# A change to a kernel

A Trainium2 kernel in raw Bass. Each change is traced through the code before it is run; then its result is given, and at the end why.

## The inputs

From the reference program:

~~~python
D_MODEL = 2048
BATCH = 1
SEQ = 256
DEPTH = 2
PLE_DIM = 256
EPS = 1e-6
RW_HEAD_DIM = 64
RW_WIDTH = D_MODEL // 4
RW_HEADS = RW_WIDTH // RW_HEAD_DIM
RW_DECAY_RANK = 32
RW_AAA_RANK = 32
RW_GATE_RANK = 96
RW_LN_EPS = 64e-5
RW_COLS = 3 * RW_WIDTH + RW_DECAY_RANK + RW_AAA_RANK + RW_GATE_RANK
GD_HEAD_DIM = 128
GD_WIDTH = 3 * D_MODEL // 8
GD_HEADS = GD_WIDTH // GD_HEAD_DIM
GD_CONV = 5
GD_CHUNK = 64
GD_COLS = 4 * GD_WIDTH + 4 * GD_HEADS
ML_V_DIM = 128
ML_QK_DIM = 64
ML_WIDTH = D_MODEL - RW_WIDTH - GD_WIDTH
ML_HEADS = ML_WIDTH // ML_V_DIM
ML_CHUNK = 64
ML_GATE_CAP = 15.0
ML_COLS = 2 * ML_HEADS * ML_QK_DIM + 2 * ML_WIDTH + 4 * ML_HEADS
N_IN = RW_COLS + GD_COLS + ML_COLS
D_FF = 11 * D_MODEL // 4
FFN_CONV = 3
kernel_name = "hybrid_rwkv7_gdn_mlstm_encoder"
~~~

The reference program's inputs, by name, type and shape:

~~~text
x: float32 [1, 256, 2048]
p: float32 [2, 1, 256, 256]
norm_mix: float32 [2, 2048]
w_in: float32 [2, 2048, 7120]
rw_shift_mu: float32 [2, 2, 1696]
rw_w0: float32 [2, 2, 512]
rw_w2: float32 [2, 2, 32, 512]
rw_a0: float32 [2, 2, 512]
rw_a2: float32 [2, 2, 32, 512]
rw_g2: float32 [2, 96, 512]
rw_k_k: float32 [2, 512]
rw_k_a: float32 [2, 512]
rw_r_k: float32 [2, 8, 64]
rw_ln_g: float32 [2, 512]
rw_ln_b: float32 [2, 512]
gd_conv_w: float32 [2, 5, 2304]
gd_a_log: float32 [2, 2, 6]
gd_dt_bias: float32 [2, 2, 6]
gd_norm_g: float32 [2, 128]
ml_i_bias: float32 [2, 2, 6]
ml_f_bias: float32 [2, 2, 6]
ml_norm_g: float32 [2, 768]
w_out: float32 [2, 2048, 2048]
norm_ffn: float32 [2, 2048]
w_up: float32 [2, 2048, 11264]
ffn_conv_w: float32 [2, 3, 11264]
ffn_conv_b: float32 [2, 11264]
w_down: float32 [2, 5632, 2048]
norm_ple: float32 [2, 2048]
w_ple_gate: float32 [2, 2048, 2048]
w_ple_proj: float32 [2, 256, 2048]
norm_final: float32 [2048]
~~~

## The kernel

This version passes the check below. Parts that the changes do not touch are left out, as marked.

~~~python
from contextlib import ExitStack
import math
import concourse.bass as bass
from concourse import mybir
from concourse.bass import ds
F32 = mybir.dt.float32
F32R = mybir.dt.float32r
BF16 = mybir.dt.bfloat16
I16 = mybir.dt.int16
ALU = mybir.AluOpType
ACT = mybir.ActivationFunctionType
AX_X = mybir.AxisListType.X
P = 128
# ... lines 14 to 17 left out
def trunk(nc, x, p, norm_mix, w_in, rw_shift_mu, rw_w0, rw_w2, rw_a0, rw_a2, rw_g2, rw_k_k, rw_k_a,
# ... lines 19 to 21 left out
    DEPTH, D, N_IN = w_in.shape
    T = x.shape[1]
    NT = T // P
    KT = D // P
# ... lines 26 to 32 left out
    GP, MP = GH // 2, MH // 2
    TAPS, FTAPS = gd_conv_w.shape[1], ffn_conv_w.shape[1]
    FF = w_down.shape[1]
    FT = FF // P
    PLE = p.shape[3]
    assert NT == 2 and GP == MP and rw_a2.shape[2] == RD and 2 * RD <= 64 and GH % 2 == 0 and MH % 2 == 0
    RING, KS = 4, 2
    KSLOTS = KT // KS
# ... lines 41 to 53 left out
    MIXED, BY_CHANNEL = ("rw", "lora", "gdq"), ("rw", "lora", "gdq", "mlq")
# ... lines 55 to 60 left out
    NO = D // 512
    NU = FT // 4
    SL_IN = 0
    SL_OUT = SL_IN + KSLOTS * NB
    SL_UP = SL_OUT + KSLOTS * NO
    SL_DOWN = SL_UP + 2 * KSLOTS * NU
    SL_PLE = SL_DOWN + NO * FT // KS
    SL = SL_PLE + KSLOTS * NO
    AHEAD = RING - 1
    TURN_SLOT = 3
    OUT_SLOTS = 2 * NO
# ... lines 72 to 78 left out
    rows, NR = {}, 0
# ... lines 80 to 82 left out
        rows[name] = NR
        NR += n
    PT = -(-NR // P)
    with ExitStack() as ctx:
        def mono(ap, k=None):
            return ap.rearrange("p a c -> p (a c)")
# ... lines 89 to 98 left out
        H = sb("H", [P, NT, D])
# ... lines 100 to 105 left out
        uhi, ulo = upair[:, :, 0, :], upair[:, :, 1, :]
# ... lines 107 to 125 left out
        small = sb("small", [P, 16])
# ... lines 127 to 148 left out
        TN = [sb(f"TN{d}", [P, 4, P]) for d in range(2)]
        TT = [sb(f"TT{d}", [P, 4, P]) for d in range(2)]
        XS = [sb(f"XS{d}", [P, 4, P]) for d in range(2)]
# ... lines 152 to 198 left out
        pT = XS[0][:, :, :].rearrange("p a c -> p (a c)").rearrange("p (k t) -> p k t", t=T)
        ps = [ctx.enter_context(nc.psum_tensor(f"ps{i}", [P, 512], F32)) for i in range(8)]
# ... lines 201 to 213 left out
        S = {n: sem(n) for n in NAMES}
# ... lines 215 to 268 left out
        def third(ap, k):
            return ap.rearrange("p (k c) -> p k c", k=k)
# ... lines 271 to 279 left out
        def _(sp):
            for t in range(NT):
                sp.dma_start(H[:, t, :], x[0, t * P:(t + 1) * P, :]).then_inc(S["h_in"], 16)
# ... lines 283 to 298 left out
            with sp.Fori(0, DEPTH) as L:
                base = sp.snap(L * SL)
                gated = sp.snap(L * NU + (NU + 1))
                for i, b in enumerate(blocks):
                    if i == 1:
# ... lines 304 to 306 left out
                        sp.wait_ge(S["ut_ready"], L * 24 + 8)
# ... lines 308 to 325 left out
                sp.wait_ge(S["ut_ready"], L * 24 + 16)
# ... lines 327 to 344 left out
            sp.wait_ge(S["ut_ready"], DEPTH * 24)
# ... lines 346 to 353 left out
        def _(pool):
# ... lines 355 to 393 left out
            with pool.Fori(0, DEPTH) as L:
                base = pool.snap(L * SL)
# ... lines 396 to 449 left out
                pool.wait_ge(S["slot_done"], base + (RING + SL_IN + KSLOTS * (NB - 1) + 2))
# ... lines 451 to 463 left out
                def split_lo(at_slot, slot):
                    pool.wait_ge(S["lo_ready"], at_slot + (RING + slot))
                    pool.wait_ge(S["hi_ready"], at_slot + (slot + 1))
                    pool.tensor_tensor(wlo[:, slot % RING, :, :], ring[:, slot % RING, :, :],
                                       whi[:, slot % RING, :, :].bitcast(F32), ALU.subtract).then_inc(S["lo_ready"], 1)
# ... lines 469 to 521 left out
        def _(pe):
# ... lines 523 to 528 left out
            def mm(o_, a, b, start, stop):
                return pe.matmul(o_, a, b, start=start, stop=stop, skip_group_check=True)
            def turn(o_, a):
                n = a.shape[0]
                return pe.transpose(o_, a, ident[0:n, 0:n])
            def slot_wait(base, slot):
                pe.wait_ge(S["lo_ready"], base + (RING + slot + 1))
# ... lines 536 to 545 left out
            def token_product(hi, lo, slot0, base, kt, bank_of, before=None, after=None, at_slot=None):
                for i in range(NO):
                    if before:
                        before(i)
                    for k in range(kt // KS):
                        slot = slot0 + kt // KS * i + k
                        if at_slot:
                            at_slot(i, k)
                        slot_wait(base, slot)
                        for t in range(NT):
                            for kk in range(KS):
                                c = KS * k + kk
                                last = product(ps[bank_of(i, t)][:, :], (hi[:, c, t * P:(t + 1) * P], lo[:, c, t * P:(t + 1) * P]),
                                               wparts(slot, kk, 0, 512), c == 0, c == kt - 1)
                        last.then_inc(S["slot_done"], 1)
                    if after:
                        after(i)
            def rw_norms(c, n, banks=(1, 5)):
                pe.wait_ge(S["rw_sq"], n + 1)
                mm(ps[banks[0]][:, 0:T], headones[:], ch[:, 2, :], True, True).then_inc(S["rw_ssq"], 1)
# ... lines 566 to 591 left out
            def invert(m2, nt, between=None, inside=None):
# ... lines 593 to 595 left out
                for lv in range(LEV):
                    for d in range(2):
# ... lines 598 to 606 left out
                        for j in range(4):
                            if lv < LEV - 1:
                                last = mm(ps[4 * d][:, j * P:(j + 1) * P], nt(d, j), TN[d][:, j, :], True, True)
                            else:
                                last = mm(ps[4 * d][:, 64 * j:64 * j + 64], nt(d, j)[E, :], TN[d][E, j, E], True, True)
                        last.then_inc(S["inv_x"], 1)
                    for d in range(2):
# ... lines 614 to 621 left out
                        if lv == LEV - 2:
                            for j in range(4):
                                last = mm(ps[4 * d][E, 64 * j:64 * j + 64], TT[d][:, j, E], XS[d][:, j, E], True, True)
                            last.then_inc(S["inv_q"], 1)
                        for j in range(4):
                            if lv < LEV - 1:
                                last = mm(ps[4 * d + 2][:, j * P:(j + 1) * P], XS[d][:, j, :], TT[d][:, j, :], True, True)
                            else:
                                last = mm(ps[4 * d + 2][:, 64 * j:64 * j + 64], XS[d][F, j, :], TT[d][F, j, F], True, True)
                        last.then_inc(S["inv_t"], 1)
                    if between and lv in between:
                        between[lv]()
            def inverted(m2, d):
                if d:
# ... lines 636 to 658 stand in the diff
                        for d in range(2):
                            last = mm(ps[banks[j]][:, d * T:(d + 1) * T], w2sb[RD * j:RD * (j + 1), d, c * P:(c + 1) * P],
                                      zlora[RD * j:RD * (j + 1), 0, :], True, True)
                    last.then_inc(S["lora_psum"], 1)
# ... lines 663 to 684 left out
                        last.then_inc(S["gate_psum"], 1)
                for i, (kind, b, c0, tiles) in enumerate(blocks):
                    if i >= 2:
                        pe.wait_ge(S["blk_evac"], nb + (i - 1))
# ... lines 689 to 707 stand in the diff
                            for kk in range(KS):
                                u = KS * k + kk
                                hi, lo = wparts(slot, kk, off, P)
                                mm(ps[g + c][:, :], hi, upair[:, u, :, :], u == 0, False)
                                last = mm(ps[g + c][:, 0:T], lo, uhi[:, u, :], False, u == KT - 1)
                        for t in range(0 if tiles else NT):
                            w = width((kind, b, c0, tiles))
                            for kk in range(KS):
                                u = KS * k + kk
                                last = product(ps[g + t][:, 0:w], (uhi[:, u, t * P:(t + 1) * P], ulo[:, u, t * P:(t + 1) * P]),
                                               wparts(slot, kk, 0, w), u == 0, u == KT - 1)
# ... lines 719 to 729 left out
                def rw_pair(c, more):
# ... lines 731 to 747 left out
                    def keys_turned():
                        for d in range(2):
                            pe.wait_ge(S["rw_scc"], n8 + (d + 5))
                            F = FIRST[d]
                            for j in range(2):
                                last = turn(ps[4 * d + 3][:, T + j * P:T + (j + 1) * P], KB[d][:, j, F * P:(F + 1) * P])
# ... lines 754 to 890 left out
                def out_slot(g, s, banks=OUT_BANKS):
# ... lines 892 to 897 left out
                    slot_wait(base, slot)
# ... lines 899 to 904 left out
                for i in range(GP):
# ... lines 906 to 946 left out
                    for h in range(2):
                        for t in range(NT):
                            last = turn(ps[3][:, (2 * h + t) * P:(2 * h + t + 1) * P], AR[h][:, t, 0, :])
# ... lines 950 to 958 left out
                    for d in range(2):
# ... lines 960 to 962 left out
                        for h in range(2):
                            last = mm(ps[4 * d][:, h * P:(h + 1) * P], TT[d][:, 2 * h + F, :], TN[d][:, 2 * h + F, :], True, True)
                        last.then_inc(S["gd_u"], 1)
                    pe.wait_ge(S["ml_numc"], n2 + 2)
                    for d in range(2):
                        F = FIRST[d]
                        pe.wait_ge(S["gd_uf"], n2 + (d + 1))
                        for h in range(2):
                            last = mm(ps[4 * d + 2][:, h * P:(h + 1) * P], XS[d][:, h, :], ufg[d][:, h, :], True, True)
# ... lines 972 to 996 left out
                    for s in range(6, OUT_SLOTS):
                        out_slot(i, s)
                turn_out(GP)
# ... lines 1000 to 1006 stand in the diff
                    if opening and g:
                        pe.wait_ge(S["rep_ready"], L * 2 + 2)
# ... lines 1009 to 1015 stand in the diff
                            turn_scales(L * 3 + 2, 7)
                        slot_wait(la, slot)
                        for c in range(4):
                            for kk in range(KS):
# ... lines 1020 to 1022 left out
                                last = mm(ps[4 * g + c][:, 0:T], lo, uhi[:, u, :], False, u == KT - 1)
                        last.then_inc(S["slot_done"], 1)
                for g in range(2):
                    up_block(pe.snap(L * NU), base, g, opening=True)
                with pe.Fori(1, NU) as i:
                    n = pe.snap(L * NU + i)
                    la = pe.snap(base + i * (2 * KSLOTS))
                    for g in range(2):
                        up_block(n, la, g)
                pe.wait_ge(S["up_gsum"], L * NU + (NU + 1))
                def between_slots(i, k):
                    if i == 2 and k == 0:
                        pe.wait_ge(S["up_vsum"], L * NU + (NU + 1))
# ... lines 1036 to 1050 stand in the diff
                            for t in range(NT):
                                last = turn(ps[7][:, (2 * kk + t) * P:(2 * kk + t + 1) * P], pin[:, t, kk * P:(kk + 1) * P])
                        last.then_inc(S["p_turned"], 1)
                def before(i):
# ... lines 1055 to 1071 stand in the diff
            def a(o_, i_, f, **kw):
                return act.activation(o_, i_, f, **kw)
            def squares(n, i, junk):
                act.drain()
                act.wait_ge(S["h_chunk"], n + (i + 1))
                for t in range(NT):
                    k = NO * t + i
                    if t:
                        act.drain()
                    a(junk, H[:, t, 512 * i:512 * i + 512], ACT.Square, accum_out=ssum[:, k:k + 1])
            def rms(q):
                for t in range(NT):
                    act.drain()
                    a(small[:, 12:12 + NO], ssum[:, NO * t:NO * (t + 1)], ACT.Copy, accum_out=small[:, t:t + 1])
                act.drain()
                return a(small[:, 2:2 + NT], small[:, 0:NT], ACT.Sqrt, scale=1.0 / D, bias=epsb[:, 0:1])\
                    .then_inc(S["rms_ready"], 1)
            def rsqrt(o_, i_, scale, bias):
                a(o_, i_, ACT.Ln, scale=scale, bias=bias)
                act.drain()
                return a(o_, o_, ACT.Exp, scale=-0.5)
            def rw_keys(c):
                kc = rows["k_k"] + c
                a(ch[:, 1, :], zrw[:, c + RC, :], ACT.Copy, scale=par[:, kc:kc + 1])
                act.drain()
                a(ch[:, 2, :], ch[:, 1, :], ACT.Square).then_inc(S["rw_sq"], 1)
            def rw_factors(c):
                for d in range(2):
                    last = a(ch[:, 5 - 5 * d, :], swa[c][:, 1, d, :], ACT.Identity,
                      scale=par[:, rows["k_a"] + c:rows["k_a"] + c + 1], bias=k_a1[:, c:c + 1])
                return last
            def rw_norms(c, n, logs, exps, banks=(1, 5)):
                if logs:
                    act.wait_ge(S["rw_ssq"], n + 1)
                    a(ch[:, 3, :], ps[banks[0]][:, 0:T], ACT.Ln, bias=epsb[:, 0:1])
                    if c > 1:
                        act.wait_ge(S["rw_var"], n - 1)
                        a(st[:, 2, :], st[:, 1, :], ACT.Ln, scale=1.0 / 64, bias=epsb[:, 1:2])
                if exps:
                    act.drain()
                    a(ch[:, 3, :], ch[:, 3, :], ACT.Exp, scale=-0.5)
                    if c > 1:
                        a(st[:, 2, :], st[:, 2, :], ACT.Exp, scale=-0.5).then_inc(S["rw_rstd"], 1)
                    rc = rows["r_k"] + c
                    a(ch[:, 2, :], zrw[:, c, :], ACT.Copy, scale=par[:, rc:rc + 1])
                    act.drain().then_inc(S["rw_rn"], 1)
                    act.wait_ge(S["rw_vt"], n + 1)
                    for j, turned in enumerate((Vr, Vm)):
                        last = a(mono(turned[c % 2], 2), ps[banks[1]][:, j * T:(j + 1) * T], ACT.Copy)
                    last.then_inc(S["rw_vtc"], 1)
            def rw_decays(c, n2, d):
                act.wait_ge(S["rw_cs"], n2 + (d + 1))
                for t in range(NT):
                    a(ew[d][:, 1, t * P:(t + 1) * P], up_to[d][:, t, :], ACT.Exp, scale=KAPPA, bias=mid[d][:, 5 + t:6 + t])
                act.drain()
                for t in range(NT):
                    a(sums[d][:, t, :], sums[d][:, t, :], ACT.Exp, scale=-KAPPA, bias=mid[d][:, t:t + 1])
                a(mid[d][:, 3 + c % 2:4 + c % 2], mid[d][:, 2:3], ACT.Exp, scale=-1.0)
                act.drain()
                a(third(ew[d][:, 2, :], 2), ahead_of[d], ACT.Copy, scale=-1.0).then_inc(S["rw_exp"], 1)
            def t1(m2, between=None):
                ml = act.snap(m2 * LEV)
                ms = act.snap(m2 * SMALL)
                for lv in range(LEV):
                    if lv == LEV - 2:
                        for d in range(2):
                            act.wait_ge(S["inv_q"], m2 + (d + 1))
                            a(TN[d][EARLY[d], :, EARLY[d]], ps[4 * d][EARLY[d], 0:2 * P].rearrange("p (j c) -> p j c", j=4), ACT.Copy)\
                                .then_inc(S["inv_tq"], 1)
                    for d in range(2):
# ... lines 1142 to 1147 left out
                        if lv < LEV - 1:
                            a(mono(TT[d][:, :, :], 4), ps[4 * d + 2][:, :], ACT.Copy).then_inc(S[f"inv_tt{d}"], 1)
# ... lines 1150 to 1153 left out
                        between(lv)
            def split_hi(base, landed, first, end):
                for slot in range(first, end):
                    w = slot_width(slot)
# ... lines 1158 to 1168 stand in the diff
                            k = 4 * g + c
                            last = a(uhi[:, k, t * P:(t + 1) * P], bank[:, c, :], ACT.Copy, scale=par[:, row + k:row + k + 1])
# ... lines 1171 to 1182 stand in the diff
                        return
                    if kind in MIXED:
                        act.wait_ge(S["blk_taps"], L * count_to(NB, MIXED) + count_to(i, MIXED))
                    else:
                        act.wait_ge(S["blk_evac"], L * NB + (i + 1))
                    if kind == "lora":
                        a(zlora[0:RD, 0, :], zlora[0:RD, 0, :], ACT.Tanh)
                        a(zlora[0:RG, 1, :], zlora[0:RG, 1, :], ACT.Sigmoid).then_inc(S["lora_act"], 1)
# ... lines 1191 to 1196 left out
                    if kind == "mlt":
                        z = zmt[:, :, max(MW, MT_W // 4 * b):min(2 * MW, MT_W // 4 * (b + 1))]
                        a(z, z, ACT.Sigmoid).then_inc(S["ml_sig"], 1)
                def lora(c, banks):
                    act.wait_ge(S["lora_psum"], L * 4 + (c + 1))
                    for j, nm in enumerate(("w0", "a0")):
                        for d in range(2):
                            col = rows[nm] + RC * d + c
                            last = a(swa[c][:, j, d, :], ps[banks[j]][:, d * T:(d + 1) * T], ACT.Sigmoid, bias=par[:, col:col + 1])
# ... lines 1206 to 1234 left out
                def centre(i):
# ... lines 1236 to 1239 left out
                    for c, w in enumerate(tiles):
# ... lines 1241 to 1244 left out
                        else:
                            col = rows["conv"] + TAPS // 2 * 3 * GH + 3 * b + c
                            sc, dst = par[:, col:col + 1], zgd[:, 3 * b + c, :]
                        last = a(dst, blk_raw[0:w, c, :], ACT.Copy, scale=sc)
                    last.then_inc(S["blk_centre"], 1)
                for i, (kind, b, c0, tiles) in enumerate(blocks):
# ... lines 1251 to 1259 stand in the diff
                            a(rstd_row, ps[3][:, 0:T], ACT.Copy).then_inc(S["rep_ready"], 1)
                        if k == 1 and i:
                            centre(i - 1)
                        if k == 6 and 0 < i < NB - 2:
# ... lines 1264 to 1267 left out
                    act.wait_ge(S["slot_done"], sl + (RING + end))
# ... lines 1269 to 1272 left out
                def gate_factors(lv):
                    if lv == 1:
                        act.wait_ge(S["gd_sp"], L + 1)
                        a(gpar[:, 1, :], gpar[:, 1, :], ACT.Exp)
                        a(gx[:, 1, :, :], gx[:, 1, :, :], ACT.Exp, scale=-1.0)
# ... lines 1278 to 1280 left out
                        a(gy[:, 1, :, :], gy[:, 0, :, :], ACT.Tanh, scale=1.0 / ML_GATE_CAP).then_inc(S["ml_tanh"], 1)
                    if lv == 3:
                        act.wait_ge(S["ml_f"], L + 1)
                        fg = gy[:, 1, :, 2 * MH:4 * MH]
                        a(fg, fg, ACT.Exp, scale=-1.0)
# ... lines 1286 to 1295 left out
                def rw_pair(c, more):
# ... lines 1297 to 1305 left out
                    def between_levels(lv):
# ... lines 1307 to 1315 left out
                        if lv == 1:
                            for d in range(2):
                                act.wait_ge(S["rw_sc"], n6 + (d + 5))
                                a(mono(KBt[d][:, :, :], 2), ps[4 * d + 3][:, T:2 * T], ACT.Copy).then_inc(S["rw_scc"], 1)
# ... lines 1320 to 1331 left out
                    for src, dst, k, done in (("rw_u", uf, 0, "rw_uf"), ("rw_pv2", rf, 1, "rw_rf2"), ("rw_u2", uf, 1, "rw_uf2")):
                        for d in range(2):
                            bank = {"rw_u": ps[4 * d][:, 0:P], "rw_pv2": ps[4 * d + 2][:, 0:P], "rw_u2": ps[4 * d][:, P:2 * P]}[src]
                            act.wait_ge(S[src], n2 + (d + 1))
                            a(dst[d][:, k, :], bank, ACT.Copy).then_inc(S[done], 1)
# ... lines 1337 to 1339 left out
                def ml_pair(n2, lv):
                    if lv == 2:
                        for d in range(2):
                            act.wait_ge(S["ml_arg"], n2 + (d + 1))
                            a(ml_flat(d), ml_flat(d), ACT.Exp, scale=-1.0).then_inc(S["ml_d"], 1)
                def turned_out(q):
                    for t in range(NT):
                        act.wait_ge(S["yt_psum"], q + (t + 1))
                        a(yhi[:, :, t * P:(t + 1) * P], third(ps[(1, 5)[t]][:, :], 4), ACT.Copy).then_inc(S["yt_hi"], 1)
# ... lines 1349 to 1356 left out
                for i in range(GP):
# ... lines 1358 to 1370 left out
                    if i == 0:
                        act.wait_ge(S["ml_backc"], L + 1)
                        a(mgates[:, 2, :, :], mgates[:, 1, :, :], ACT.Exp, scale=-1.0).then_inc(S["ml_expm"], 1)
# ... lines 1374 to 1381 left out
                    a(mono(Vt, 4), ps[2][:, :], ACT.Copy).then_inc(S["gd_vtc"], 1)
                    act.wait_ge(S["gd_kt"], n + 1)
                    a(mono(OT, 4), ps[3][:, :], ACT.Copy).then_inc(S["gd_ktc"], 1)
# ... lines 1385 to 1397 left out
                    for src, dst, lo, done in (("gd_u", ufg, 0, "gd_uf"), ("gd_us", KBt, T, "gd_usc")):
# ... lines 1399 to 1402 left out
                        for d in range(2):
                            act.wait_ge(S[src], n2 + (d + 1))
                            a(mono(dst[d][:, :, :], 2), ps[4 * d][:, lo:lo + T], ACT.Copy).then_inc(S[done], 1)
# ... lines 1406 to 1414 left out
                hq, uq = act.snap(L * (3 * NO) + NO), act.snap(L * 24 + 8)
                for i in range(NO):
                    first = SL_OUT + OUT_SLOTS * GP + 2 * i + AHEAD
# ... lines 1418 to 1421 left out
                    if i:
                        turned_hi("ut_psum", "ut_hi", uq, rows["norm1"], (i - 1,))
                turned_hi("ut_psum", "ut_hi", uq, rows["norm1"], (NO - 1,))
                def up_centre(i, n, g):
# ... lines 1426 to 1428 left out
                    for c in range(4):
                        tap = rows["fconv"] + FTAPS // 2 * 2 * FT + FT * g + c
                        bias = rows["fbias"] + FT * g + c
                        last = a(up_buf(g)[:, c, :], up_raw(g)[:, c, :], ACT.Identity, scale=par[:, ds(i * 4 + tap, 1)],
                                 bias=par[:, ds(i * 4 + bias, 1)])
                    last.then_inc(S["up_vact" if g else "up_gact"], 1)
                def up_block(i, n, sli, lai, g, before):
                    first = SL_UP + KSLOTS * g + AHEAD
                    split_hi(sli, lai, first, first + 1)
                    if before is None:
                        squares(hq, NO - 1, mono(XS[1][:, :, :]))
                    split_hi(sli, lai, first + 1, first + 2)
                    if before:
                        up_centre(*before)
                    else:
                        rms(L * 3 + 2)
                    split_hi(sli, lai, first + 2, first + 5)
# ... lines 1446 to 1448 left out
                    split_hi(sli, lai, first + 5, first + KSLOTS)
                    if before is None:
# ... lines 1451 to 1458 left out
                up_block(0, n0, sl, la, 0, None)
                up_block(0, n0, sl, la, 1, (0, n0, 0))
# ... lines 1461 to 1466 left out
                split_hi(sl, la, SL_DOWN + AHEAD, SL_DOWN + AHEAD + 2)
                up_centre(NU - 1, act.snap(L * NU + (NU - 1)), 1)
                hq, uq = act.snap(L * (3 * NO) + 2 * NO), act.snap(L * 24 + 16)
                for i in range(NO):
                    first = SL_DOWN + FT // KS * i + AHEAD
                    split_hi(sl, la, first if i else first + 2, first + TURN_SLOT)
                    if i:
# ... lines 1474 to 1492 stand in the diff
            rms(3 * DEPTH + 1)
            act.wait_ge(S["rstd_ready"], 3 * DEPTH + 1)
            for h in range(2):
                cols = slice(h * D // 2, (h + 1) * D // 2)
                a(weighted[:, 1, cols], weighted[:, 1, cols], ACT.Copy, scale=small[:, 5:6]).then_inc(S["fin_out1"], 1)
        @block.vector
        def _(v):
# ... lines 1500 to 1502 left out
            v.sem_inc(S["h_chunk"], NO)
            MUL, ADD, SUB, MAX, MIN = ALU.mult, ALU.add, ALU.subtract, ALU.max, ALU.min
            def row_scales(q):
                v.wait_ge(S["rms_ready"], q)
                v.reciprocal(small[:, 4:4 + NT], small[:, 2:2 + NT]).then_inc(S["rstd_ready"], 1)
            def take_params(n):
# ... lines 1509 to 1533 stand in the diff
                        for c in range(4 if row is not None else 0):
                            k = 4 * g + c
                            last = v.scalar_tensor_tensor(ulo[:, k, t * P:(t + 1) * P], bank[:, c, :], par[:, row + k:row + k + 1],
                                                          uhi[:, k, t * P:(t + 1) * P].bitcast(F32), MUL, SUB)
                        last.then_inc(S[ready_sem], 1)
            def add_taps(groups):
                for k in range(len(groups[0][2])):
                    for psum, z, taps in groups:
# ... lines 1542 to 1544 left out
                    if k < len(groups[0][2]) - 1:
                        v.drain()
                return last
            def add_residual(i, end, sl):
                v.wait_ge(S["slot_done"], sl + (RING + end))
                for t in range(NT):
                    hh = H[:, t, 512 * i:512 * i + 512]
                    last = v.tensor_tensor(hh, hh, ps[2 * i + t][:, :], ADD)
                last.then_inc(S["h_chunk"], 1)
            def invert_start(d, nt):
# ... lines 1555 to 1557 left out
                v.transpose(mono(TN[d][:, :, :], 4), mono(TT[d][:, :, :], 4)).then_inc(S["inv_tn1"], 1)
            def invert(m2, between=None, before_last=None):
                ml = v.snap(m2 * LEV)
                for lv in range(LEV):
                    for d in range(2):
# ... lines 1563 to 1565 left out
                        if lv < LEV - 1:
                            v.tensor_tensor(XS[d][:, :, :], third(ps[4 * d][:, :], 4), bmid(lev[d][:, lv + 1, :], 4), MUL)\
                                .then_inc(S["inv_xs"], 1)
                        else:
                            v.tensor_copy(XS[d][LATE[d], :, EARLY[d]], ps[4 * d][LATE[d], 0:2 * P].rearrange("p (j c) -> p j c", j=4))\
                                .then_inc(S["inv_xs"], 1)
                    for d in range(2):
# ... lines 1573 to 1575 left out
                        if lv < SMALL:
                            v.transpose(mono(TN[d][:, :, :], 4), ps[4 * d + 2][:, :]).then_inc(S["inv_tn"], 1)
                        elif lv == SMALL:
                            v.tensor_copy(mono(TT[0][:, :, :], 4), ps[2][:, :]).then_inc(S["inv_th"], 1)
# ... lines 1580 to 1589 left out
            def head_out(i, n, fam, gain, gate, col):
# ... lines 1591 to 1595 left out
                v.drain()
                o4 = OL.rearrange("p (h t) c -> p h t c", h=2)
                for t in range(NT):
                    last = v.tensor_tensor(YB[:, t, ds(i * T + col, T)].rearrange("p (h c) -> p h c", h=2), o4[:, :, t, :],
# ... lines 1600 to 1609 stand in the diff
                    v.memset(sums[d][:, :, P * d:P * d + 1], 0.0)
                    for t in range(NT):
                        o_, i_ = up_to[d][:, t, :], sw[:, t * P:(t + 1) * P]
                        if d:
# ... lines 1614 to 1625 left out
                def taps_of(i):
                    kind, b, c0, tiles = blocks[i]
                    groups = []
                    for c, w in enumerate(tiles):
                        if kind == "gdq":
                            z = zgd[:, 3 * b + c, :]
                            cols = [(k - TAPS // 2, rows["conv"] + k * 3 * GH + 3 * b + c) for k in range(TAPS) if k != TAPS // 2]
                        elif kind == "rw":
                            z = zrw[:, RC * b + c, :]
                            cols = [(-1, rows["mu"] + RC * b + c), (1, rows["mu1"] + RC * b + c)]
                        else:
                            z = zlora[0:w, c, :]
                            m = rows[("mu_wa", "mu_g")[c]]
                            cols = [(-1, m), (1, m + 1)]
                        groups.append((blk_raw[0:w, c, :], z, [(o_, par[0:w, m:m + 1]) for o_, m in cols]))
                    return groups
                for i, (kind, b, c0, tiles) in enumerate(blocks):
                    g = 4 * (1 - i % 2)
                    end = SL_IN + KSLOTS * (i + 1)
                    groups = taps_of(i - 1) if i and blocks[i - 1][0] in MIXED else []
# ... lines 1646 to 1652 stand in the diff
                                v.wait_ge(S["blk_centre"], L * count_to(NB, MIXED) + count_to(i - 1, MIXED))
                            else:
                                v.drain()
                            last = add_taps([(raw, z, taps[k:k + 1]) for raw, z, taps in groups])
# ... lines 1657 to 1677 left out
                    else:
                        v.wait_ge(S["slot_done"], sl + (RING + end))
                        zt, w = (zgt, GT_W // 2) if kind == "gdt" else (zmt, MT_W // 4)
                        for t in range(NT):
                            last = v.tensor_scalar(zt[:, t, w * b:w * b + w], ps[g + t][:, 0:w], small[:, 4 + t:5 + t], None, MUL)
# ... lines 1683 to 1802 left out
                def ml_pair(i, n, n2, stage):
                    if stage == 0:
# ... lines 1805 to 1810 left out
                        v.tensor_copy(small[0:MH, 8:10], ident[0:MH, ds(i * 2, 2)]).then_inc(S["ml_in"], 1)
# ... lines 1812 to 1851 left out
                for i in range(GP):
# ... lines 1853 to 1910 left out
                    for d in range(2):
                        v.wait_ge(S["gd_state"], n2 + (d + 1))
                        v.tensor_copy(mono(S0g[d], 2), ps[4 * d + 2][:, 0:T]).then_inc(S["gd_s0"], 1)
# ... lines 1914 to 1941 left out
                    if i == GP - 1:
                        v.wait_ge(S["lo_ready"], sl + (RING + SL_OUT + OUT_SLOTS * GP))
# ... lines 1944 to 1950 left out
                uq = v.snap(L * 24 + 8)
                for i in range(NO):
                    first = SL_OUT + OUT_SLOTS * GP + 2 * i + AHEAD
# ... lines 1954 to 1968 left out
                def up_taps(i, n, g):
# ... lines 1970 to 1972 left out
                    groups = []
                    for c in range(4):
                        taps = [(k - FTAPS // 2, par[:, ds(i * 4 + (rows["fconv"] + k * 2 * FT + FT * g + c), 1)])
                                for k in range(FTAPS) if k != FTAPS // 2]
                        groups.append((up_raw(g)[:, c, :], up_buf(g)[:, c, :], taps))
                    last = add_taps(groups)
                    last.then_inc(S["up_vconv" if g else "up_gconv"], 1)
                def up_block(sli, g, before):
                    first = SL_UP + KSLOTS * g + AHEAD
                    split_lo(sli, first, first + 1)
                    if before:
                        i, n, gg = before
                        up_sum(n, gg)
                        split_lo(sli, first + 1, first + 3)
                        up_taps(i, n, gg)
                        split_lo(sli, first + 3, first + KSLOTS)
                    else:
                        split_lo(sli, first + 1, first + 2)
                        row_scales(L * 3 + 2)
                        split_lo(sli, first + 2, first + KSLOTS)
                n0 = v.snap(L * NU)
                up_block(sl, 0, None)
                v.wait_ge(S["rep_ready"], L * 2 + 2)
                up_block(sl, 1, (0, n0, 0))
# ... lines 1997 to 2001 left out
                split_lo(sl, SL_DOWN + AHEAD, SL_DOWN + AHEAD + 1)
                up_sum(v.snap(L * NU + (NU - 1)), 1)
                split_lo(sl, SL_DOWN + AHEAD + 1, SL_DOWN + AHEAD + 2)
                up_taps(NU - 1, v.snap(L * NU + (NU - 1)), 1)
                uq = v.snap(L * 24 + 16)
                for i in range(NO):
                    first = SL_DOWN + FT // KS * i + AHEAD
                    split_lo(sl, first if i else first + 2, first + TURN_SLOT)
                    if i:
                        turned_lo("ut_hi", "ut_ready", uq, rows["norm2"], (i - 1,))
# ... lines 2012 to 2022 stand in the diff
                        v.wait_ge(S["p_turned"], L + 1)
                        v.tensor_copy(pT[:, :, :].rearrange("p k t -> p (k t)"), ps[7][:, :]).then_inc(S["pt_ready"], 1)
                    v.wait_ge(S["ple_sig"], L * NO + (i + 1))
# ... lines 2026 to 2032 stand in the diff
                        last = v.tensor_tensor(hh, hh, mono(TN[t][:, :, :], 4), ADD)
                    last.then_inc(S["h_chunk"], 1)
                v.drain().then_inc(S["h_ready"], 1)
            v.wait_ge(S["nf_in"], 16)
            for t in range(NT):
                v.tensor_tensor(weighted[:, t, :], H[:, t, :], Z[:, 0:D], MUL)
            v.drain()
            v.wait_ge(S["rms_ready"], 3 * DEPTH + 1)
            v.reciprocal(small[:, 4:4 + NT], small[:, 2:2 + NT]).then_inc(S["rstd_ready"], 1)
            v.drain()
            for h in range(2):
                cols = slice(h * D // 2, (h + 1) * D // 2)
                v.tensor_scalar(weighted[:, 0, cols], weighted[:, 0, cols], small[:, 4:5], None, MUL).then_inc(S["fin_out0"], 1)
# ... lines 2046 to 2065 left out
~~~

## The check

Each version is built for the chip and then run in the instruction-level simulator with its race detector on. The run must end, and the outputs must be finite and agree with the reference within bounds. A version can fail by a data race, a semaphore race, a deadlock, NaN or inf, wrong values, a read of memory that it has not written, or a refusal by the build. The simulator fills memory that was never written with NaN and refuses most reads of bytes that still belong to an earlier tile.

## Change 1, to the kernel above

~~~diff
--- before.py
+++ after.py
@@ -636,23 +636,24 @@
                     pe.wait_ge(S["inv_tt1"], m2 * (LEV // 2) + LEV)
                 else:
                     pe.wait_ge(S["inv_th"], m2 + 2)
+            def turn_chunk(q, g, bank):
+                pe.wait_ge(S["h_chunk"], q)
+                for t in range(NT):
+                    for c in range(4):
+                        last = turn(ps[bank + t][:, c * P:(c + 1) * P], H[:, t, (4 * g + c) * P:(4 * g + c + 1) * P])
+                    last.then_inc(S["ut_psum"], 1)
+            for g in range(2):
+                turn_chunk(NO, g, 2 * g)
             pe.wait_ge(S["rows_in"], ROWS_TOTAL)
             turn_params((6, 7))
             for L in range(DEPTH):
                 base = pe.snap(L * SL)
-                def turn_chunk(n, g, bank=None):
-                    pe.wait_ge(S["h_chunk"], L * (3 * NO) + (n * NO + g + 1))
-                    for t in range(NT):
-                        for c in range(4):
-                            last = turn(ps[(2 * g if bank is None else bank) + t][:, c * P:(c + 1) * P], H[:, t, (4 * g + c) * P:(4 * g + c + 1) * P])
-                        last.then_inc(S["ut_psum"], 1)
+                hq = L * (3 * NO)
                 def turn_scales(q, bank):
                     pe.wait_ge(S["rstd_ready"], q)
                     for t in range(NT):
                         last = mm(ps[bank][:, t * P:(t + 1) * P], small[:, 4 + t:5 + t].to_broadcast([P, P]), ident[:], True, True)
                     last.then_inc(S["rep_psum"], 1)
-                for g in range(2):
-                    turn_chunk(0, g)
                 nb = pe.snap(L * NB)
                 def lora(c, banks):
                     for j in range(2):
@@ -689,19 +690,18 @@
                     g = 4 * (1 - i % 2)
                     if i == 0:
                         pe.wait_ge(S["par_ready"], L + 1)
-                        pe.wait_ge(S["h_chunk"], L * (3 * NO) + NO)
+                        pe.wait_ge(S["ut_ready"], L * 24 + (4 if L else 2))
                     if i == 1:
                         pe.wait_ge(S["rep_ready"], L * 2 + 1)
                     for k in range(KSLOTS):
                         slot = SL_IN + KSLOTS * i + k
-                        if i == 0 and k == 6:
-                            pe.wait_ge(S["ut_ready"], L * 24 + 8)
+                        if i == 0 and k in (2, 4, 6):
+                            pe.wait_ge(S["ut_ready"], L * 24 + (k + 2))
+                        if i == 0 and k == 2:
+                            for chunk in (2, 3):
+                                turn_chunk(hq + NO, chunk, 2 * (chunk - 2))
+                        if i == 0 and k == 7:
                             turn_scales(L * 3 + 1, 3)
-                        if i == 0 and k % 2 == 0:
-                            pe.wait_ge(S["ut_ready"], L * 24 + (k + 2))
-                        if i == 0 and k in (1, 3):
-                            pe.wait_ge(S["ut_ready"], L * 24 + (k + 1))
-                            turn_chunk(0, 2 + k // 2, k // 2 * 2)
                         slot_wait(base, slot)
                         for c in range(len(tiles or ())):
                             off = 2 * RD * c if kind == "lora" else P * c
@@ -1000,7 +1000,7 @@
                 pe.wait_ge(S["wo_evac"], L * (GP * NO) + GP * NO)
                 for s in range(OUT_SLOTS):
                     if s > 1 and s % 2:
-                        turn_chunk(1, s // 2 - 1)
+                        turn_chunk(hq + (NO + s // 2), s // 2 - 1, 2 * (s // 2 - 1))
                     out_slot(GP, s, [(2 * i, 2 * i + 1) for i in range(NO)])
                 def up_block(n, la, g, opening=False):
                     pe.wait_ge(S["up_vsum" if g else "up_gsum"], n + 1)
@@ -1009,7 +1009,7 @@
                     for k in range(KSLOTS):
                         slot = SL_UP + KSLOTS * g + k
                         if opening and g == 0 and k == 1:
-                            turn_chunk(1, NO - 1)
+                            turn_chunk(hq + 2 * NO, NO - 1, 2 * (NO - 1))
                         if opening and g == 0 and k % 2 == 0:
                             pe.wait_ge(S["ut_ready"], L * 24 + (8 + max(4, k + 2)))
                         if opening and g == 0 and k == 6:
@@ -1036,15 +1036,19 @@
                     if i == 0 and k == (FT - 4) // KS:
                         pe.wait_ge(S["up_done"], L * NU + (NU + 1))
                     if i > 0 and k == TURN_SLOT:
-                        turn_chunk(2, i - 1)
+                        turn_chunk(hq + (2 * NO + i), i - 1, 2 * (i - 1))
                 token_product(ghi, glo, SL_DOWN, base, FT, lambda i, t: 2 * i + t, at_slot=between_slots)
-                turn_chunk(2, NO - 1)
                 def channels(i, k):
                     if i == 1 and k == 4:
                         pe.wait_ge(S["rows_in"], L * ROWS_TOTAL + 2 * ROWS_TOTAL)
+                        pe.wait_ge(S["h_chunk"], hq + (3 * NO + 1))
                         turn_params((6, 7))
+                    if i == 0 and k == 1:
+                        turn_chunk(hq + 3 * NO, NO - 1, 2 * (NO - 1))
                     if i == 0 and k % 2 == 0:
-                        pe.wait_ge(S["ut_ready"], L * 24 + (16 + max(4, k + 2)))
+                        pe.wait_ge(S["ut_ready"], L * 24 + (16 + max(6, k + 2)))
+                    if i == NO - 1 and k in (5, 6) and L + 1 < DEPTH:
+                        turn_chunk(hq + (3 * NO + NO - 1), k - 5, 4 + 2 * (k - 5))
                     if i == 0 and k == KSLOTS - 1:
                         pe.wait_ge(S["pin_in"], L * 16 + 16)
                         for kk in range(PLE // P):
@@ -1055,17 +1059,17 @@
                     if i >= 2:
                         pe.wait_ge(S["h_chunk"], L * (3 * NO) + (3 * NO + i - 1))
                 def after(i):
-                    if i == 1:
+                    if i == 2:
                         pe.wait_ge(S["par_ready"], L + 2)
                     if i == 0:
                         pe.wait_ge(S["proj_in"], L * 48 + 48)
                         pe.wait_ge(S["pt_ready"], L + 1)
                     for t in range(NT):
                         for k in range(PLE // P):
-                            last = mm(ps[4 * (i % 2) + 2 + t][:, :], pT[:, k, t * P:(t + 1) * P],
+                            last = mm(ps[4 * (1 - i % 2) + 2 + t][:, :], pT[:, k, t * P:(t + 1) * P],
                                       projw[:, k, 512 * i:512 * i + 512], k == 0, k == PLE // P - 1)
                     last.then_inc(S["ple_psum"], 1)
-                token_product(uhi, ulo, SL_PLE, base, KT, lambda i, t: 4 * (i % 2) + t, before, after, channels)
+                token_product(uhi, ulo, SL_PLE, base, KT, lambda i, t: 4 * (1 - i % 2) + t, before, after, channels)
         @block.scalar
         def _(act):
             act.wait_ge(S["consts"], 1)
@@ -1158,11 +1162,11 @@
                     act.wait_ge(S[f"landed{slot % RING}"], landed + 16 * (slot // RING + 1))
                     act.wait_ge(S["slot_done"], base + (slot + 1))
                     a(whi[:, slot % RING, :, 0:w], ring[:, slot % RING, :, 0:w], ACT.Copy).then_inc(S["hi_ready"], 1)
-            def turned_hi(psum_sem, hi_sem, q8, row=None, groups=range(4), banks=8):
+            def turned_hi(psum_sem, hi_sem, q8, row=None, groups=range(4), first=0):
                 for g in groups:
                     for t in range(NT):
                         act.wait_ge(S[psum_sem], q8 + (2 * g + t + 1))
-                        bank = third(ps[2 * g % banks + t][:, :], 4)
+                        bank = third(ps[(first + 2 * g) % 8 + t][:, :], 4)
                         if row is None:
                             last = a(uhi[:, 4 * g:4 * g + 4, t * P:(t + 1) * P], bank, ACT.Copy)
                         for c in range(4 if row is not None else 0):
@@ -1171,12 +1175,14 @@
                         last.then_inc(S[hi_sem], 1)
             for i in range(NO - 1):
                 squares(0, i, mono(XS[1][:, :, :]))
-            split_hi(0, 0, 0, AHEAD)
+            split_hi(0, 0, 0, 1)
+            act.wait_ge(S["par_ready"], 1)
+            for g in range(2):
+                turned_hi("ut_psum", "ut_hi", 0, rows["norm0"], (g,))
+                split_hi(0, 0, 1 + g, 2 + g)
             for L in range(DEPTH):
                 sl = act.snap(L * SL)
                 la = act.snap(L * (16 * SL // RING))
-                act.wait_ge(S["par_ready"], L + 1)
-                turned_hi("ut_psum", "ut_hi", act.snap(L * 24), rows["norm0"], banks=4)
                 def activated(i):
                     kind, b = blocks[i][:2]
                     if kind in ("rw", "mlq") or (kind, b) == ("mlt", 0):
@@ -1251,9 +1257,10 @@
                     end = SL_IN + KSLOTS * (i + 1)
                     for k in range(1, KSLOTS + 1):
                         split_hi(sl, la, end - KSLOTS + AHEAD + (k - 1), end - KSLOTS + AHEAD + k)
-                        if i == 0 and k == 1:
+                        if i == 0 and k in (1, 2):
+                            turned_hi("ut_psum", "ut_hi", L * 24, rows["norm0"], (1 + k,), first=4)
+                        if i == 0 and k == 4:
                             squares(act.snap(L * (3 * NO)), NO - 1, mono(XS[1][:, :, :]))
-                        if i == 0 and k == 2:
                             rms(L * 3 + 1)
                         if i == 0 and k == KSLOTS:
                             act.wait_ge(S["rep_psum"], L * 2 + 1)
@@ -1474,19 +1481,26 @@
                         squares(hq, i - 1, mono(scores[1][:, 0, :, :]))
                         turned_hi("ut_psum", "ut_hi", uq, rows["norm2"], (i - 1,))
                     split_hi(sl, la, first + TURN_SLOT, first + FT // KS)
-                turned_hi("ut_psum", "ut_hi", uq, rows["norm2"], (NO - 1,))
-                squares(hq, NO - 1, mono(XS[1][:, :, :]))
-                rms(L * 3 + 3)
                 for i in range(NO):
                     end = SL_PLE + KSLOTS * (i + 1)
-                    split_hi(sl, la, end - KSLOTS + AHEAD, end + AHEAD)
+                    for k in range(KSLOTS):
+                        split_hi(sl, la, end - KSLOTS + AHEAD + k, end - KSLOTS + AHEAD + (k + 1))
+                        if i == 0 and k == 0:
+                            turned_hi("ut_psum", "ut_hi", uq, rows["norm2"], (NO - 1,))
+                        if i == 0 and k == 3:
+                            squares(hq, NO - 1, mono(XS[1][:, :, :]))
+                            rms(L * 3 + 3)
+                        if i == NO - 1 and k == 5 and L + 1 < DEPTH:
+                            act.wait_ge(S["par_ready"], L + 2)
+                        if i == NO - 1 and k in (5, 6) and L + 1 < DEPTH:
+                            turned_hi("ut_psum", "ut_hi", L * 24 + 24, rows["norm0"], (k - 5,), first=4)
                     if i:
                         squares(act.snap(L * (3 * NO) + 3 * NO), i - 1, mono(XS[1][:, :, :]))
                     else:
                         act.wait_ge(S["rstd_ready"], L * 3 + 3)
                     act.wait_ge(S["slot_done"], sl + (RING + end))
                     for t in range(NT):
-                        last = a(mono(TN[t][:, :, :], 4), ps[4 * (i % 2) + t][:, :], ACT.Sigmoid, scale=small[:, 4 + t:5 + t])
+                        last = a(mono(TN[t][:, :, :], 4), ps[4 * (1 - i % 2) + t][:, :], ACT.Sigmoid, scale=small[:, 4 + t:5 + t])
                     last.then_inc(S["ple_sig"], 1)
             a(small[:, 10:11], epsb[:, 0:1], ACT.Sqrt)
             squares(3 * NO * DEPTH, NO - 1, mono(XS[1][:, :, :]))
@@ -1509,25 +1523,26 @@
                 v.wait_ge(S["par_turned"], n)
                 v.tensor_copy(par[:, 0:4 * P], ps[6][:, :])
                 v.tensor_copy(par[:, 4 * P:PT * P], ps[7][:, 0:(PT - 4) * P])
-                v.drain()
+                v.drain().then_inc(S["par_ready"], 1)
+            def mix_params():
                 for dst, m0, m1, k in ((0, rows["mu"], rows["mu"] + 3 * RC, 3 * RC), (3 * RC, rows["mu_wa"], rows["mu_wa"] + 1, 1),
                                        (3 * RC + 1, rows["mu_g"], rows["mu_g"] + 1, 1)):
                     v.tensor_tensor(mu_mid[:, dst:dst + k], par[:, m0:m0 + k], par[:, m1:m1 + k], ADD)
                 v.drain()
                 v.tensor_scalar(k_a1[:, :], par[:, rows["k_a"]:rows["k_a"] + RC], -1.0, 1.0, MUL, ADD)
                 v.tensor_scalar(mu_mid[:, :], mu_mid[:, :], -1.0, 1.0, MUL, ADD)
-                v.drain().then_inc(S["par_ready"], 1)
+                v.drain()
             def split_lo(base, first, end):
                 for slot in range(first, end):
                     w = slot_width(slot)
                     v.wait_ge(S["hi_ready"], base + (slot + 1))
                     v.tensor_tensor(wlo[:, slot % RING, :, 0:w], ring[:, slot % RING, :, 0:w],
                                     whi[:, slot % RING, :, 0:w].bitcast(F32), SUB).then_inc(S["lo_ready"], 1)
-            def turned_lo(hi_sem, ready_sem, q8, row=None, groups=range(4), banks=8):
+            def turned_lo(hi_sem, ready_sem, q8, row=None, groups=range(4), first=0):
                 for g in groups:
                     for t in range(NT):
                         v.wait_ge(S[hi_sem], q8 + (2 * g + t + 1))
-                        bank = third(ps[2 * g % banks + t][:, :], 4)
+                        bank = third(ps[(first + 2 * g) % 8 + t][:, :], 4)
                         if row is None:
                             last = v.tensor_tensor(ulo[:, 4 * g:4 * g + 4, t * P:(t + 1) * P], bank,
                                                    uhi[:, 4 * g:4 * g + 4, t * P:(t + 1) * P].bitcast(F32), SUB)
@@ -1600,10 +1615,12 @@
                                            gate(t), MUL)
                 last.then_inc(S[fam + "_done"], 1)
             take_params(1)
-            split_lo(0, 0, AHEAD)
+            split_lo(0, 0, 1)
+            for g in range(2):
+                turned_lo("ut_hi", "ut_ready", 0, rows["norm0"], (g,))
+                split_lo(0, 1 + g, 2 + g)
             for L in range(DEPTH):
                 sl = v.snap(L * SL)
-                turned_lo("ut_hi", "ut_ready", v.snap(L * 24), rows["norm0"], banks=4)
                 def rw_decays(c, d):
                     v.wait_ge(S["lora_ready"], L * 4 + (c + 1))
                     sw = swa[c][:, 0, d, :]
@@ -1646,7 +1663,10 @@
                     rounds = len(groups[0][2]) if groups else 0
                     for k in range(KSLOTS):
                         split_lo(sl, end - KSLOTS + AHEAD + k, end - KSLOTS + AHEAD + k + 1)
-                        if i == 0 and k == 1:
+                        if i == 0 and k < 2:
+                            turned_lo("ut_hi", "ut_ready", L * 24, rows["norm0"], (2 + k,), first=4)
+                        if i == 0 and k == 3:
+                            mix_params()
                             row_scales(L * 3 + 1)
                         if k < rounds:
                             if k == 0:
@@ -2012,11 +2032,16 @@
                     split_lo(sl, first + TURN_SLOT, first + FT // KS)
                     add_residual(i, SL_DOWN + FT // KS * (i + 1), sl)
                 v.drain().then_inc(S["h_ready"], 1)
-                turned_lo("ut_hi", "ut_ready", uq, rows["norm2"], (NO - 1,))
-                row_scales(L * 3 + 3)
                 for i in range(NO):
                     end = SL_PLE + KSLOTS * (i + 1)
-                    split_lo(sl, end - KSLOTS + AHEAD, end + AHEAD)
+                    for k in range(KSLOTS):
+                        split_lo(sl, end - KSLOTS + AHEAD + k, end - KSLOTS + AHEAD + (k + 1))
+                        if i == 0 and k == 0:
+                            turned_lo("ut_hi", "ut_ready", uq, rows["norm2"], (NO - 1,))
+                        if i == 0 and k == 3:
+                            row_scales(L * 3 + 3)
+                        if i == NO - 1 and k in (5, 6) and L + 1 < DEPTH:
+                            turned_lo("ut_hi", "ut_ready", L * 24 + 24, rows["norm0"], (k - 5,), first=4)
                     if i == 1:
                         take_params(L + 2)
                     if i == 0:
@@ -2026,7 +2051,7 @@
                     v.wait_ge(S["ple_psum"], L * NO + (i + 1))
                     for t in range(NT):
                         s_ = mono(TN[t][:, :, :], 4)
-                        v.tensor_tensor(s_, s_, ps[4 * (i % 2) + 2 + t][:, :], MUL)
+                        v.tensor_tensor(s_, s_, ps[4 * (1 - i % 2) + 2 + t][:, :], MUL)
                     v.drain()
                     for t in range(NT):
                         hh = H[:, t, 512 * i:512 * i + 512]
~~~

### Trace

1. The diff, hunk by hunk:
   - PE: `turn_chunk(q, g, bank)` is hoisted. Chunks 0 and 1 of layer 0 are turned before the loop into banks 0-3.
   - PE block 0: a `ut_ready` wait replaces the `h_chunk` wait. Chunks 2 and 3 are turned at k=2 into banks 0-3, and `turn_scales` moves to k=7.
   - PE out, up and down calls get explicit counts and banks.
   - PE PLE: chunk 3 of norm2 is turned at i=0, k=1. The next layer's chunks 0 and 1 are turned at i=3, k=5 and 6, into banks 4-7. Parities flip, and `h_chunk` and `par_ready` waits move.
   - ACT: `turned_hi` takes `first`. The prologue, block 0 and the PLE are interleaved with `split_hi`.
   - DVE: `par_ready` moves ahead of `mix_params`, `turned_lo` takes `first`, and the same interleaving is made.

2. Constants: KT=16, KS=2, KSLOTS=8, NO=4, NT=2, AHEAD=3. `h_chunk` starts at 4 and gains 12 a layer. `ut_psum`, `ut_hi` and `ut_ready` gain 24 a layer. The out call now waits `hq + (NO + s // 2)`; the old one gave 4+g+1 with g=s//2-1, which is the same. The opening up call gives 8 both ways, and down gives 8+i both ways. L is a Python integer on these three engines, so `L * 24` is a number.

3. Prologue. PE turns chunks 0 and 1 at `h_chunk` 4 into banks 0 and 2 (each with the next bank), raising `ut_psum` to 4. `turn_params((6, 7))` follows on other banks. ACT splits slot 0, waits `par_ready` 1, and reads bank (0+2g)%8 = 0, 2: a match. DVE takes the parameters, splits slot 0, then runs `turned_lo` and splits slots 1 and 2. Does this cycle? PE needs nothing from the splits before the loop, and ACT needs PE and `par_ready`. It ends with three slots split on both engines, which is AHEAD. The ident wait for PE lies in left-out lines.

4. Block 0, L=0. PE waits `ut_ready` 2; slots 0 and 1 read channels 0-3, which is chunk 0. At k=2 it waits 4, then turns chunks 2 and 3 into banks 0-3. Wait 4 means both earlier chunks were read by DVE after ACT, so those banks are free. ACT and DVE use `first=4`: (4+4)%8=0 and (4+6)%8=2, a match. k=4 waits 6 for channels 8-11, and k=6 waits 8 for channels 12-15.

5. Could block 0 stall? ACT at k=1 splits slot 3, then waits `ut_psum` 6; PE reaches that turn after slots 0 and 1, already split. ACT at k=2 splits slot 4, needing slot 0 done, and takes chunk 3. ACT at k=4 splits slot 6 before `squares` and `rms`. DVE at k=3 splits slot 6, runs `mix_params`, and waits `rms_ready`. PE at k=7 waits `rstd_ready`; slots up to 6 need only splits made earlier. No cycle. Bank 3 for `turn_scales` was released by `ut_ready` 8 at k=6.

6. Does ACT read `mu_mid` or `k_a1` before they are written, now that `par_ready` comes first? `mix_params` ends in `v.drain()`, then `row_scales` raises `rstd_ready`, PE raises `rep_psum`, and ACT waits `rep_psum` at i=0, k=8. `centre(i - 1)` begins at i=1, so the printed consumers come after. DVE's own groups are empty at i=0. Any use by Pool stands in left-out lines.

7. PLE opening. Banks for i=0 are now 4,5 and 6,7. k=0 waits `ut_ready` 16+6: chunks 0-2 of norm2 have been read, and chunk 2 was turned after `h_chunk` 11, so the residual read of banks 4 and 5 is closed. At k=1 chunk 3 goes to banks 6 and 7 after `h_chunk` 12, the residual that read them. Channels 0-11 serve k=0 to 5; k=6 waits 24. The pin transpose into bank 7 at k=7 follows that wait. `after(0)` overwrites bank 7 only after `pt_ready`, raised by DVE's copy.

8. Progress there: ACT and DVE split PLE slot 3 at k=0, then need the turn at PE k=1, which needs slot 0 and `h_chunk` 12; DVE added that residual earlier. `row_scales` at k=3 meets `rms` at ACT k=3. The norm2 `par` read of chunk 3 by ACT now happens in PLE i=0, but DVE waits `ut_hi` 16+8 before `take_params` at i=1, so the overwrite of `par` is ordered after it.

9. Banks 6 and 7 at i=1, k=4: `turn_params` could meet DVE's multiply from bank 6+t of i=0. The added `h_chunk` wait at 3*NO+1 = 13 follows that multiply and its drain. i=1 itself uses banks 0-3, whose residuals and turns are done. i=2 returns to 4-7: `before(2)` waits 13, and `after(2)` waits `par_ready` L+2, closing `take_params`'s reads.

10. PLE i=3, layer 0: the product uses banks 0,1 and `after` uses 2,3. At k=5 PE waits `h_chunk` 15, so i=2's sigmoid read of 4,5 and multiply from 6,7 are over. Chunks go to banks 4 and 6; readers use (4+0)%8=4 and (4+2)%8=6. H columns 0-1023 already have their residuals from i=0 and 1.

11. Does ACT overwrite `uhi` that PE is still reading? Chunk 0 is channels 0-3, read in i=3 by slots 0 and 1; chunk 1 is channels 4-7, slots 2 and 3. The turns come after slot 4 and slot 5. ACT waits `ut_psum` from those transposes, and the Trainium skill's TensorE page states that matmuls start and complete in program order. DVE's `ulo` write follows `ut_hi`. That closes the hazard.

12. Cycle test at i=3: ACT's split at k=5 needs PE slot 4, which precedes the turn. PE's wait for 15 needs DVE's i=2 finish, which needs `ple_sig` 3 and `ple_psum` 3, both earlier. ACT's `par_ready` L+2 comes from i=1. PE slots 5 and 6 were split by k=3. It moves.

13. Layer 1 entry: block 0 writes banks 4-7 after `ut_ready` 24+4, so both early chunks have left those banks. The removed `h_chunk` 16 wait is no longer needed there, since PLE i=3 sits in 0-3; the turn into 0-3 at k=2 waits `hq + NO` = 16, after that residual. The last layer skips the early turns, so `ut_ready` ends at 48 = DEPTH*24, as SP expects.

14. Weighing: every printed bank, count and buffer reuse traced is ordered. The riskiest new access is the overwrite of `uhi` and banks 4-7 during PLE i=3; it is closed by the `hq + (3 * NO + NO - 1)` wait and by `ut_psum` following slots 0-3. What remains is in left-out Pool and SP lines. The forecast is a pass.

Verdict before the run: it passes the check (chance of passing: 85 in 100).

### Result

The version passed the check. It also gave the right result on a Trainium2 chip.

## Why change 1 passed

A near version failed with a data race:

~~~text
PsumBankConflict: PSUM bank conflict (core 0): Activation READ(ps3) and the earlier PE WRITE(ps3) both use PSUM bank 3, partitions 0-31, and nothing orders them: the earlier instruction is PE instruction #88 and engine Activation is only synchronized with PE instructions through #69.
Prior Instruction I-3520 :  PE Matmult out=[dt.float32@ps3_set:[[512, 128], [1, 512]]] in=[dt.float32r@upair_53_set+3584:[[8192, 128], [1, 512]], dt.float32r@whi_51_set+3584:[[4096, 128], [1, 128]]] start_tensor_calc=False stop_tensor_calc=False tile_size=(128, 128) tile_position=(0, 0) 
[cut]
~~~

From that version to this one:

~~~diff
--- before.py
+++ after.py
@@ -699,6 +699,6 @@
                             pe.wait_ge(S["ut_ready"], L * 24 + (k + 2))
                         if i == 0 and k == 2:
-                            for g in (2, 3):
-                                turn_chunk(hq + NO, g, 2 * (g - 2))
+                            for chunk in (2, 3):
+                                turn_chunk(hq + NO, chunk, 2 * (chunk - 2))
                         if i == 0 and k == 7:
                             turn_scales(L * 3 + 1, 3)
~~~

The place where it could most easily have broken is the name `g` in PE's block loop. `g = 4 * (1 - i % 2)` sets block 0's bank base to 4, and the products write `ps[g + c]`. Inside the `k` loop, the new turn of two chunks runs at `k == 2`. Because it iterates as `for chunk in (2, 3)`, `g` stays 4: products keep to banks 4-7 while the turns use banks 0-3.

The near version wrote `for g in (2, 3)`. Python leaves `g` at 3 afterwards, so from `k == 2` the products go to `ps[3 + c]`. The message shows this: a 512-column matmul into ps3, with operand offset 3584 = 7 × 512 in `upair`, hence u = 7, k = 3. The `whi` offset 3584 = 3 × 1024 + 512 gives ring slot 3, kk = 1, and c = 0. With `g` at 4 it would have been ps4.

The reader in conflict is Activation on ps3, likely `turned_hi` for chunk 3, t = 1, with `first=4`: (4 + 6) % 8 + 1 = 3. Its `ut_psum` wait covers the turn only, not the later product. The deciding rule is Python scoping in the code, with the message's bank rule, which the PSUM page also states: two engines may not use one bank and quadrant at once.

The trace in hindsight. Steps 4 and 10 to 13 decide the pass: turns and products sit in separate banks, and reuse waits for `ut_ready` or `h_chunk`. Step 13 takes "block 0 writes banks 4-7" as given. That is true, but no step checks that `g` keeps its value of 4 across the added inner loop, the one risk the near run exposes. Steps 3, 6 and 14 rest partly on left-out lines: the ident wait, any use by Pool of `mu_mid` and `k_a1`, and the SP and Pool lines. The pass in the simulator settles those doubts for the checker, and the chip gave the right result too.

To carry over. When a loop is added inside an unrolled Python loop body, check whether its loop variable already names a bank base or index that later lines of that body still use.
